# A change to a kernel

A Trainium2 kernel in raw Bass. Each change is traced through the code before it is run; then its result is given, and at the end why.

## The inputs

From the reference program:

~~~python
D_MODEL = 1024
BATCH = 1
SEQ = 128
DEPTH = 1
DEC_BATCH = 1
DEC_SEQ = 1024
PAST_LEN = 128
GRID_W = 64
N_DIR = 2
N_DN_HEADS = 8
DN_HEAD_DIM = 128
D_DN = N_DN_HEADS * DN_HEAD_DIM
D_RG = 1024
N_RG_BLOCKS = 8
RG_BLOCK = D_RG // N_RG_BLOCKS
D_MIX = D_DN + D_RG
CONV_W = 4
CONV_PAD_L = 2
CONV_PAD_R = CONV_W - 1 - CONV_PAD_L
CHUNK = 64
RG_C = 8.0
EPS = 1e-6
OFF_Z = 3 * D_DN
OFF_B = 4 * D_DN
OFF_A = OFF_B + N_DIR * N_DN_HEADS
OFF_RX = OFF_A + N_DIR * N_DN_HEADS
OFF_RG = OFF_RX + D_RG
D_IN = OFF_RG + D_RG
kernel_name = 'hybrid_deltanet_rglru_diffusion_step'
_drawn_inputs = setup_inputs
def setup_inputs(seed: int = 0) -> dict:
    key = jax.random.key(seed)
    ks = jax.random.split(key, 23)
    f32 = jnp.float32
    nrm = lambda k, shape, s: s * jax.random.normal(k, shape, f32)
    L = DEPTH
    dt = jnp.exp(jax.random.uniform(ks[14], (L, N_DIR, N_DN_HEADS), f32, math.log(1e-3), math.log(1e-1)))
    u = jax.random.uniform(ks[22], (L, N_DIR, D_RG), f32, 0.9, 0.999)
    log_sig = jnp.log(u) / RG_C
    return {
        'x_prompt': nrm(ks[0], (BATCH, SEQ, D_MODEL), 1.0),
        'x_sample': nrm(ks[1], (DEC_BATCH, DEC_SEQ, D_MODEL), 1.0),
        'state_delta': nrm(ks[2], (DEC_BATCH, L, N_DIR, N_DN_HEADS, DN_HEAD_DIM, DN_HEAD_DIM), 0.3),
        'state_rglru': nrm(ks[3], (DEC_BATCH, L, N_DIR, D_RG), 0.5),
        'c': nrm(ks[4], (DEC_BATCH, D_MODEL), 1.0),
        'c_ctx': nrm(ks[5], (D_MODEL,), 1.0),
        'ada_w': nrm(ks[6], (L, D_MODEL, 3 * D_MODEL), D_MODEL ** -0.5),
        'ada_b': nrm(ks[7], (L, 3 * D_MODEL), 0.02),
        'pre_norm_w': 1.0 + nrm(ks[8], (L, D_MODEL), 0.02),
        'post_norm_w': 1.0 + nrm(ks[9], (L, D_MODEL), 0.02),
        'w_in': nrm(ks[10], (L, D_MODEL, D_IN), D_MODEL ** -0.5),
        'w_out': nrm(ks[11], (L, D_MIX, D_MODEL), D_MIX ** -0.5),
        'dn_conv_w': nrm(ks[12], (L, CONV_W, 3 * D_DN), CONV_W ** -0.5),
        'dn_a_log': jnp.log(jax.random.uniform(ks[13], (L, N_DIR, N_DN_HEADS), f32, 1.0, 16.0)),
        'dn_dt_bias': dt + jnp.log(-jnp.expm1(-dt)),
        'dn_norm_w': 1.0 + nrm(ks[15], (L, DN_HEAD_DIM), 0.02),
        'rg_conv_w': nrm(ks[16], (L, CONV_W, D_RG), CONV_W ** -0.5),
        'rg_conv_b': nrm(ks[17], (L, D_RG), 0.01),
        'rg_w_r': nrm(ks[18], (L, N_DIR, N_RG_BLOCKS, RG_BLOCK, RG_BLOCK), RG_BLOCK ** -0.5),
        'rg_b_r': nrm(ks[19], (L, N_DIR, D_RG), 0.01),
        'rg_w_i': nrm(ks[20], (L, N_DIR, N_RG_BLOCKS, RG_BLOCK, RG_BLOCK), RG_BLOCK ** -0.5),
        'rg_b_i': nrm(ks[21], (L, N_DIR, D_RG), 0.01),
        'rg_lam': log_sig - jnp.log(-jnp.expm1(log_sig)),
    }
def setup_inputs(seed=0):
    import zlib
    import numpy as np
    out = dict(_drawn_inputs(seed))
    spreads = {}
    factors = {'state_delta': 4.599,
     'state_rglru': 5.957,
     'post_norm_w': 15.892,
     'dn_norm_w': 27.297,
     'rg_conv_b': 3.656,
     'rg_b_r': 44.057,
     'rg_b_i': 8.0}
    for name, (base, spread) in spreads.items():
        noise = np.random.default_rng([zlib.crc32(name.encode()), seed]).standard_normal(out[name].shape)
        drawn = base * np.exp(spread * noise) if base else spread * noise
        out[name] = __import__('jax').numpy.asarray(drawn.astype(out[name].dtype))
    for name, factor in factors.items():
        out[name] = (out[name] * factor).astype(out[name].dtype)
    return out
~~~

## The kernel

This version passes the check below. Parts that the changes do not touch are left out, as marked.

~~~python
import math
from contextlib import ExitStack
import numpy as np
import concourse.bass as bass
from concourse import mybir
ALU = mybir.AluOpType
ACT = mybir.ActivationFunctionType
AX = mybir.AxisListType
F32 = mybir.dt.float32
F32R = mybir.dt.float32r
P = 128
D = 1024
KT = D // P
HEADS = 8
NCH = 9
# ... lines 16 to 19 left out
GROUPS = [(0, 386), (386, 384), (770, 384)]
DIRS = 2
INST = DIRS * NCH
OFF_B = 4 * D
OFF_RX = OFF_B + 4 * HEADS
OFF_RG = OFF_RX + D
EPS = 1e-6
MASKED = -1e30
BLK = 32
# ... lines 29 to 38 stand in the diff
    def __init__(self, sem, before, per_head):
        self.sem, self.before, self.per_head = sem, before, per_head
    def at(self, head, n):
        return head * self.per_head + (self.before + n)
# ... lines 43 to 48 left out
        self.engine, self.sem, self.n = engine, sem, 0
# ... lines 50 to 61 left out
def hybrid_layer(nc, x_prompt, x_sample, state_delta, state_rglru, c, c_ctx, ada_w, ada_b, pre_norm_w,
# ... lines 63 to 66 left out
    with ctx:
        def sem(name):
            return ctx.enter_context(nc.semaphore(name))
# ... lines 70 to 81 left out
        with ExitStack() as plain:
            hT, w_raw, w_hi = (plain.enter_context(nc.sbuf_tensor(n, [P, sizes[of]], kind))
                               for n, of, kind in (("hT", "hT", F32), ("w_raw", "w", F32), ("w_hi", "w_hi", F32R)))
            arena = plain.enter_context(nc.sbuf_tensor("arena", [P, total - FIRST], F32))
        with ExitStack() as split:
            hT_lo, w_lo, _, hT_hi = (split.enter_context(nc.sbuf_tensor(n, [P, sizes[of]], F32R))
                                     for n, of in (("hT_lo", "hT"), ("w_lo", "w"), ("w_gap", "w_hi"), ("hT_hi", "hT_hi")))
        with nc.sbuf_tensor("wo", [P, W_WORDS], F32) as wo:
# ... lines 90 to 92 left out
        with nc.sbuf_tensor("ot", [P, OT_WORDS], F32) as ot:
# ... lines 94 to 96 left out
        at, off = {}, 0
# ... lines 98 to 105 left out
        w_raw = w_raw[:, :].rearrange("p (s k n) -> p s k n", s=2, k=KT)
        w_lo, w_hi = (t[:, :].rearrange("p (s k n) -> p s k n", s=2, k=KT) for t in (w_lo, w_hi))
        raw = view("raw").rearrange("p (j t) -> p j t", j=2)
# ... lines 109 to 123 left out
        RA, RB, RC, RH = (view("rg", i * TW, TW) for i in range(4))
# ... lines 125 to 128 left out
        ident = view("ident")
# ... lines 130 to 135 left out
        colsA, colsB = view("colsA"), view("colsB")
# ... lines 137 to 159 left out
        rconvw = colsA[:, 96:128].rearrange("p (j t) -> p j t", j=4)
        B_C, B_PRE, B_CB, B_BR, B_BI, B_LAM, B_ST, B_NW, B_AB, B_ROWS = 0, 16, 24, 32, 48, 64, 80, 96, 97, 113
        base = [at["hT_hi"]]
# ... lines 163 to 169 stand in the diff
        mod_row = view("Zt", 0, 512)
        assert base[0] <= at["Zt"]
        square_out = view("rg", 3 * TW, D)
        base[0] = at["nmat"]
        G_rows = early(2 * TOK).rearrange("p (d t) -> p d t", d=2)
        baT = early(TW)
        N_SP = NCH * 16 + 16
        sp_y, sp_e, sp_z, sp_z2, sp_p, sp_r = (early(N_SP) for _ in range(6))
        assert base[0] <= at["sub"]
        dt_bias, a_log = small[:, 56:72], small[:, 72:88]
        mod_ab = small[:, 0:32].rearrange("p (s k) -> p s k", s=4)
        silu_c = small[:, 32:48].rearrange("p (s k) -> p s k", s=2)
        scale_sum = small[:, 88:104].rearrange("p (s k) -> p s k", s=2)
        x_ss = hc[:, 0:NCH]
        base[0] = W_WORDS
        adaw_gate = early(KT * D).rearrange("p (k n) -> p k n", k=KT)
        silu_c_late = early(16).rearrange("p (s k) -> p s k", s=2)
        assert base[0] <= at["kq"]
        gate_row = vT[0:2, 0:D]
        banks = [ctx.enter_context(nc.psum_tensor(f"bank{i}", [P, 512], F32)) for i in range(8)]
        scr_G = nc.dram_tensor("scr_G", (DIRS, HEADS, TOK), F32, kind="Internal").ap()
        scr_o = nc.dram_tensor("scr_o", (2 * HEADS, P, TOK), F32, kind="Internal").ap()
# ... lines 192 to 198 stand in the diff
        mod_row_made_v, mod_row_made_a, mod_turned = sem("mod_row_made_v"), sem("mod_row_made_a"), sem("mod_turned")
        silu_c_stored, gate_in, gate_done, gate_row_made, gate_stored = (
            sem(n) for n in ("silu_c_stored", "gate_in", "gate_done", "gate_row_made", "gate_stored"))
# ... lines 202 to 205 left out
        x_normed, x_turned, h_made_v, h_made_a = sem("x_normed"), sem("x_turned"), sem("h_made_v"), sem("h_made_a")
        h_modded_v, h_modded_a = sem("h_modded_v"), sem("h_modded_a")
        ba_done, baT_made, ba_turned, ba_made = sem("ba_done"), sem("baT_made"), sem("ba_turned"), sem("ba_made")
        h_hi_made, h_lo_made = sem("h_hi_made"), sem("h_lo_made")
# ... lines 210 to 214 left out
        w_loaded = [Count(sem("w_loaded0"), 4, 3), Count(sem("w_loaded1"), 5, 3)]
        w_hi_made = Count(sem("w_hi_made"), 9, 6)
        w_lo_made = Count(sem("w_lo_made"), 9, 6)
        projected = Count(sem("projected"), 24, 18)
        proj_taken = Count(sem("proj_taken"), 24, 18)
# ... lines 220 to 292 left out
        gate_post = early(2 * D).rearrange("p (b n) -> p b n", b=2)
        post_b = y_junk = early(D)
        assert base[0] <= at["ident"]
        y_ss = hc[:, 271:279]
        SECTION = {"z": 3 * D, "gate": OFF_RG, "k": D, "q": 0, "v": 2 * D, "rx": OFF_RX}
# ... lines 298 to 309 left out
        def blk(q):
            return slice(BLK * q, BLK * q + BLK)
        def diagonals(d):
            return (block_in, block_T) if d else (block_T, block_in)
        def head_part(d, first=0, n=NCH):
            return slice(NCH * d + first, NCH * d + first + n)
        HALVES = (slice(0, 64), slice(64, P))
        PARTS = ((0, 5), (5, 4))
        JOIN_BANKS = ((2, 4), (3, 5))
        SCORE_BANKS = (5, 6, 7, 2, 3)
        block = ctx.enter_context(nc.Block())
        @block.sync
        def _(sp):
            sp.dma_start(rowsA[0:96, :], dn_conv_w[0].rearrange("j (t p) -> (j t) p", p=P)).then_inc(rows_in, 16)
            sp.dma_start(rowsA[96:128, :], rg_conv_w[0].rearrange("j (t p) -> (j t) p", p=P)).then_inc(rows_in, 16)
            for first, src in ((B_C, c_ctx.rearrange("(k p) -> k p", p=P)), (B_C + 8, c[0].rearrange("(k p) -> k p", p=P)),
                               (B_PRE, pre_norm_w[0].rearrange("(k p) -> k p", p=P)),
# ... lines 327 to 331 left out
                               (B_NW, dn_norm_w), (B_AB, ada_b[0, 0:2 * D].rearrange("(k p) -> k p", p=P))):
# ... lines 333 to 336 left out
            for half in range(2):
                sp.dma_start(pos_col_in[64 * half:64 * half + 64, :], pos_col).then_inc(pos_in, 16)
            for t in range(1, NCH):
# ... lines 340 to 353 stand in the diff
            sp.dma_start(scr_c, silu_c.rearrange("p s k -> p (s k)")).then_inc(silu_c_stored, 16)
            def load_x(buf, xs, ps, tile, s):
                sp.dma_start(xs[:, buf], x_sample[0, bd(P * tile, P), :]).then_inc(s[buf], 16)
                for half in range(2):
                    sp.dma_start(ps[64 * half:64 * half + 64, buf, 0:512],
                                 pos_row[bd(2 * tile + half, 1), :].to_broadcast([64, 512])).then_inc(s[buf], 16)
            sp.wait_ge(ba_done, 1)
            load_w(1, w_tile("q", 0))
            sp.wait_ge(projected.sem, 3)
            load_w(0, w_tile("rx", 0))
            sp.wait_ge(projected.sem, 6)
            load_w(1, w_tile("v", 0))
            g_rows = Zt.rearrange("p (d c) i -> p d (c i)", d=2)
            def load_rows(head):
                for d in range(DIRS):
                    sp.dma_start(g_rows[:, d], scr_G[d, bd(head, 1), :].to_broadcast([P, TOK])).then_inc(decay_in.sem, 16)
# ... lines 370 to 376 left out
            def load_tile(j, b):
                sp.wait_ge(projected.sem, projected.at(b, 3 * j - 3))
# ... lines 379 to 385 left out
            sp.wait_ge(projected.sem, 9)
            load_w(0, w_tile("k", 1))
            sp.wait_ge(projected.sem, 12)
# ... lines 389 to 408 left out
            sp.wait_ge(projected.sem, projected.prev(h, 18))
            sp.wait_ge(proj_taken.sem, proj_taken.prev(h, 12))
            sp.wait_ge(silu_c_stored, 16)
            sp.dma_start(silu_c_late.rearrange("p s k -> p (s k)"), scr_c).then_inc(gate_in, 16)
            sp.dma_start(gate_row, ada_b[0:1, 2 * D:].to_broadcast([2, D])).then_inc(gate_in, 16)
            for q, s in enumerate((gate_in, w_out_in[0])):
                sp.dma_start(adaw_gate[:, 4 * q:4 * q + 4, :],
                             ada_w[0, 512 * q:512 * q + 512, 2 * D:].rearrange("(k p) n -> p k n", p=P)).then_inc(s, 16)
# ... lines 417 to 441 left out
            for s in range(2):
                sp.dma_start(gate_post[:, s], scr_gate[s:s + 1, :].to_broadcast([P, D])).then_inc(post_in, 16)
            sp.dma_start(post_b, post_norm_w.to_broadcast([P, D])).then_inc(post_in, 16)
            for half in range(2):
                sp.dma_start(pos_col_res[64 * half:64 * half + 64, :], pos_col).then_inc(post_in, 16)
# ... lines 447 to 474 left out
        def _(gp):
# ... lines 476 to 488 left out
            for n in range(1, NCH):
                gp.wait_ge(x_loaded[n], 16)
                gp.tensor_tensor(x_in[:, n, 512:], x_in[:, n, 512:], pos_col_in, ALU.add).then_inc(pos_col_added, 1)
# ... lines 492 to 495 left out
            gp.wait_ge(ada_done, 4)
            gp.memset(raw[:, :, 0:2], 0.0).then_inc(raw_cleared, 1)
            gp.memset(raw[:, :, RAW - 1:], 0.0).then_inc(raw_cleared, 1)
# ... lines 499 to 502 left out
            def head_col(n, to, head):
                gp.tensor_copy(hcv[to], chv[n][:, bd(head, 1)].rearrange("p a d c -> p (a d) c")).then_inc(head_cols_made.sem, 1)
# ... lines 505 to 554 left out
            def residual(buf, n):
                gp.wait_ge(xr_in[buf], n)
                for half, add in enumerate((pos_row_res[:, buf], pos_col_res)):
                    cc = slice(512 * half, 512 * half + 512)
                    gp.tensor_tensor(x_res[:, buf, cc], x_res[:, buf, cc], add, ALU.add).then_inc(xr_added, 1)
# ... lines 560 to 563 left out
        def _(pe):
            pe.wait_ge(consts_made, 1)
            pe.wait_ge(rows_in, 16 * 12)
            pe.transpose(banks[6][:, 0:P], rowsA, ident).then_inc(cols_turned, 1)
            pe.transpose(banks[7][:, 0:B_ROWS], rowsB[0:B_ROWS, :], ident[0:B_ROWS, 0:B_ROWS]).then_inc(cols_turned, 1)
# ... lines 569 to 573 left out
            def turn_x(n):
                pe.wait_ge(x_normed, n + 1)
                for half in range(2):
                    if n >= 2:
                        pe.wait_ge((h_made_v, h_made_a)[half], n - 1)
                    for k in range(4):
# ... lines 580 to 592 stand in the diff
            pe.wait_ge(silu_c_made, 1)
            for i in range(1, NCH + 2):
                if i + 1 < NCH:
# ... lines 596 to 631 stand in the diff
                    n = 3 * tile + g
                    if n >= 2:
                        pe.wait_ge(proj_taken.sem, n - 1)
                    for k in range(KT):
                        mm = split_product(banks[n % 2][:, 0:w], k == 0, k == KT - 1, tile % 2, k, slice(o, o + w))
                    mm.then_inc(projected.sem, 1)
            def project(first, count, b):
                for u in range(first, first + count):
                    j, g, k = u // 24, u % 24 // 8, u % 8
                    n = u // 8
                    if u % 24 == 0:
                        pe.wait_ge(w_lo_made.sem, w_lo_made.at(b, j + 1))
                    if k == 0:
# ... lines 645 to 650 left out
                        else:
                            pe.wait_ge(proj_taken.sem, proj_taken.at(b, n - 1))
                    o, w = GROUPS[g]
                    unread = b == HEADS - 2 and TILES[j][1] == 2
                    if not unread or k == KT - 1:
                        mm = split_product(proj_bank(n)[:, 0:w], unread or k == 0, k == KT - 1, j % 2, k, slice(o, o + w))
# ... lines 657 to 673 stand in the diff
            G_ps = banks[3][:, 0:NCH * 16].rearrange("p (c n) -> p c n", n=16)
            for d in range(DIRS):
                pe.matmul(G_ps[:, :, 8 * d:8 * d + 8], tri[:, d], g[:, :, 8 * d:8 * d + 8], start=True, stop=True)\
                  .then_inc(G_summed, 1)
# ... lines 678 to 689 left out
            def turn(src, to):
                for n, bank in enumerate(to):
                    for i in range(3):
                        ch = 3 * n + i
                        mm = pe.transpose(banks[bank][:, P * i:P * i + P], src[:, col(ch):col(ch) + P], ident)
# ... lines 695 to 701 left out
            def gate(i, b):
                d, of_input, (o, n) = i // 6, i % 6 // 3, GROUPS[i % 3]
                if i < 2:
                    pe.wait_ge(proj_taken.sem, proj_taken.at(b, 13 + i))
# ... lines 706 to 762 left out
            def join32(b):
                pe.wait_ge(Q_taken.sem, Q_taken.at(b, 4))
                for c in range(NCH):
                    for d in range(DIRS):
                        for n in range(2):
                            k, r = 2 * n + d, 2 * n + 1 - d
                            bank, diagonal = banks[JOIN_BANKS[d][n]], diagonals(d)[0][blk(r), NCH * d + c, :]
# ... lines 770 to 826 left out
            def scan(b, last=False):
# ... lines 828 to 838 left out
                for step in range(NCH):
                    chunk = (step, step if step == 0 else NCH - step)
                    if step:
# ... lines 842 to 856 left out
                        if last and step == 2:
                            pe.wait_ge(gate_in, 16 * 3)
                            pe.wait_ge(proj_taken.sem, proj_taken.prev(b, 18))
# ... lines 860 to 886 left out
                    if step == 0:
                        later_gate(10, b)
                        pe.wait_ge(proj_taken.sem, proj_taken.prev(b, 18))
# ... lines 890 to 920 left out
            for i, k in enumerate(K_ORDER):
                if i == 4:
                    turn_o(HEADS - 1)
                if i == 12:
                    pe.wait_ge(oz_made.sem, oz_made.at(HEADS - 1, 4))
                    pe.wait_ge(rg_scanned.sem, rg_scanned.at(HEADS - 1, 7))
                    pe.transpose(banks[7][0:16, 0:P], hc[:, 244:260], ident).then_inc(states_turned, 1)
# ... lines 928 to 932 left out
                for half in range(2):
                    mm = out_product(0, half, k, i == 0, i == 15)
# ... lines 935 to 939 left out
            out_tile(0, 8)
        @block.scalar
        def _(act):
# ... lines 943 to 948 stand in the diff
                        act.wait_ge(x_loaded[0], 16)
                    else:
                        act.wait_ge(x_added, i)
# ... lines 952 to 956 left out
                    act.activation(x_ss[:, i - 1:i], x_ss[:, i - 1:i], ACT.Sqrt).then_inc(x_rooted, 1)
                if i >= 3:
                    n = i - 3
# ... lines 960 to 974 stand in the diff
            def modulate(g, k):
# ... lines 976 to 1001 stand in the diff
                act.wait_ge(projected.sem, projected.at(b, n + 1))
                if j < 4:
                    if g == 0:
                        act.wait_ge(conv_done.sem, conv_done.at(b, j + 1))
                    act.activation(raw[:, j % 2, 2 + o:2 + o + w], proj_bank(n)[:, 0:w], ACT.Copy).then_inc(proj_taken.sem, 1)
                else:
# ... lines 1008 to 1011 left out
                    act.activation((sz, sg)[j - 4][:, o:o + w], proj_bank(n)[:, 0:w], ACT.Copy).then_inc(proj_taken.sem, 1)
# ... lines 1013 to 1015 left out
            high_w(1, 32)
            act.wait_ge(ba_made, 1)
            act.activation(cols["beta"], ba[:, :, 0:16], ACT.Exp, scale=-1.0).then_inc(sp_exped, 1)
            act.wait_ge(sp_ready, 2)
            own(act.activation(sp_e, sp_y, ACT.Abs))
            act.activation(sp_e, sp_e, ACT.Exp, scale=-1.0).then_inc(sp_exped, 1)
# ... lines 1022 to 1031 left out
            act.activation(kT, RA, ACT.Silu, scale=2.0).then_inc(silued.sem, 1)
# ... lines 1033 to 1035 left out
            act.activation(qT, RB, ACT.Silu, scale=2.0).then_inc(silued.sem, 1)
# ... lines 1037 to 1058 left out
            def take_gate(i, b):
                d, of_input, (o, n) = i // 6, i % 6 // 3, GROUPS[i % 3]
                to, bias = (RC, bi_h) if of_input else (late_rate if d else RA, br_h)
# ... lines 1062 to 1064 left out
            def gain_root(d, b):
                act.wait_ge(rg_u_made.sem, rg_u_made.at(b, d + 1))
                act.activation(RB, RB, ACT.Sqrt, scale=0.25).then_inc(rg_root.sem, 1)
            def phase_a(b, first=False):
                for n in range(3):
                    act.wait_ge(turned.sem, turned.next(b, n + 1))
                    ps = banks[2 + n]
                    act.activation(ktok[:, 3 * n:3 * n + 3], ps[:, 0:3 * P].rearrange("p (c d) -> p c d", d=P),
                                   ACT.Copy).then_inc(turn_taken.sem, 1)
# ... lines 1074 to 1088 left out
                act.wait_ge(proj_taken.sem, proj_taken.at(b, 6))
                act.wait_ge(rg_out_made.sem, rg_out_made.at(b, 1))
                act.activation(v_conv, raw[:, 1, 0:TW], ACT.Copy, scale=convw[:, 0, bd(b + 17, 1)]).then_inc(v_begun.sem, 1)
                take_projection(6, b)
                act.wait_ge(scores_taken.sem, scores_taken.next(b, 28))
                for q in range(4):
                    act.activation(block_in[blk(q), 0:NCH, :], nmat[blk(q), 0:NCH, blk(q)], ACT.Copy).then_inc(block_copied.sem, 1)
# ... lines 1096 to 1102 left out
                act.activation(v_conv, v_conv, ACT.Silu, scale=2.0).then_inc(silued.sem, 1)
# ... lines 1104 to 1108 left out
                for n in range(3):
                    act.wait_ge(turned.sem, turned.next(b, 3 + n + 1))
                    for i in range(3):
                        c1 = 3 * n + i
                        act.activation(vtok[:, c1], banks[2 + n][:, P * i:P * i + P], ACT.Copy,
                                       scale=hcc["rkinv"][:, c1:c1 + 1]).then_inc(turn_taken.sem, 1)
# ... lines 1115 to 1137 left out
            def joins(b, last=False):
                def place_Zt(d):
                    act.wait_ge(unblocked.sem, unblocked.at(b, d + 1))
                    m = head_part(d)
                    for q in (2 * d, 2 * d + 1):
                        act.activation(Zt[blk(q), m, blk(q)], diagonals(d)[1][blk(q), m, :], ACT.Copy).then_inc(Zt_placed.sem, 1)
                def take_join32(d):
                    m = head_part(d)
                    for n in range(2):
                        k, r, bank = 2 * n + d, 2 * n + 1 - d, banks[JOIN_BANKS[d][n]]
                        act.wait_ge(dZ_done.sem, dZ_done.at(b, 2 * d + n + 1))
                        act.activation(Z[blk(k), m, blk(r)], bank[blk(k), 0:NCH * BLK].rearrange("p (c i) -> p c i", i=BLK),
                                       ACT.Copy).then_inc(dZ_taken.sem, 1)
                        if n == d:
                            act.activation(Zt[blk(r), m, blk(k)], bank[blk(r), 0:NCH * BLK].rearrange("p (c i) -> p c i", i=BLK),
                                           ACT.Copy).then_inc(dZ_taken.sem, 1)
# ... lines 1154 to 1182 left out
                act.activation(RB, late_rate, ACT.Tanh, scale=nc8_h[:, 1:2], bias=nc8_h[:, 1:2]).then_inc(rg_t_made.sem, 1)
                act.wait_ge(rg_t_made.sem, rg_t_made.at(b, 4))
                act.activation(late_rate, late_rate, ACT.Exp, scale=c8_h[:, 1:2], bias=c8_h[:, 1:2]).then_inc(rg_t_made.sem, 1)
# ... lines 1186 to 1189 left out
            def scan(b, last=False):
                done = [0, 0]
# ... lines 1192 to 1225 left out
                if not last:
                    act.wait_ge(conv_done.sem, conv_done.at(b, 1))
                    act.wait_ge(KS_done.sem, KS_done.at(b, 16))
                    act.activation(kT, k_conv, ACT.Silu, scale=2.0).then_inc(silued.sem, 1)
# ... lines 1230 to 1232 left out
                    act.activation(qT, q_conv, ACT.Silu, scale=2.0).then_inc(silued.sem, 1)
# ... lines 1234 to 1242 left out
            def high_rows(part, loaded):
                act.wait_ge(ot_in[0], loaded)
                act.activation(rows_of(ot_hi, 0, part), rows_of(ot, 0, part), ACT.Copy).then_inc(ot_hi_made, 1)
            def high_wo(i):
                k = K_ORDER[i]
                act.wait_ge(w_out_in[k // 4], 16 if k // 4 else 32)
                act.activation(wo_hi[:, k], wo[:, k], ACT.Copy).then_inc(wo_hi_made, 1)
# ... lines 1250 to 1254 left out
            def first_decay(b):
                act.wait_ge(gate_tanh.sem, gate_tanh.next(b, 3))
                act.activation(RB, RA, ACT.Tanh, scale=nc8_h[:, 0:1], bias=nc8_h[:, 0:1]).then_inc(rg_t_made.sem, 1)
                act.wait_ge(rg_t_made.sem, rg_t_made.next(b, 1))
                act.activation(RA, RA, ACT.Exp, scale=c8_h[:, 0:1], bias=c8_h[:, 0:1]).then_inc(rg_t_made.sem, 1)
# ... lines 1260 to 1270 left out
            def high_part(buf, n, loaded):
                act.wait_ge(ot_in[buf], loaded)
                if not isinstance(n, int) or n >= 2:
                    act.wait_ge(y_done, n - 1)
                act.activation(ot_hi[:, buf], ot[:, buf], ACT.Copy).then_inc(ot_hi_made, 1)
            def y_tile(buf, n):
                act.wait_ge(y_done, n + 1)
                for half in range(2):
                    if not (isinstance(n, int) and n == 0 and half == 0):
                        act.wait_ge(y_squared, 2 * n + half)
                    act.activation(y_junk[:, 512 * half:512 * half + 512], banks[2 * buf + half][:, :], ACT.Square,
                                   accum_out=y_ss[:, 4 * buf + half:4 * buf + half + 1]).then_inc(y_squared, 1)
# ... lines 1283 to 1303 left out
        def _(dve):
# ... lines 1305 to 1307 left out
            dve.tensor_copy(colsB[:, 0:B_ROWS], banks[7][:, 0:B_ROWS]).then_inc(cols_made, 1)
            dve.wait_ge(c_tanh, 1)
            c_cols = colsB[:, 0:16].rearrange("p (s k) -> p s k", s=2)
            own(dve.scalar_tensor_tensor(silu_c, silu_c, 1.0, c_cols, ALU.add, ALU.mult))
            dve.tensor_scalar(silu_c, silu_c, 0.5, None, ALU.mult).then_inc(silu_c_made, 1)
            dve.tensor_copy(row_pick.rearrange("p (r q) -> p r q", q=64), ident[:, 0:16].unsqueeze(2).to_broadcast([P, 16, 64]))\
               .then_inc(row_pick_made, 1)
            own(dve.tensor_scalar(colsB[:, B_AB + 8:B_AB + 16], colsB[:, B_AB + 8:B_AB + 16], 1.0, None, ALU.add))
            own(dve.tensor_scalar(colsA[:, 0:96], colsA[:, 0:96], 0.5, None, ALU.mult))
            own(dve.tensor_scalar(colsB[:, B_NW:B_NW + 1], colsB[:, B_NW:B_NW + 1], -1.0, None, ALU.mult))
            own(dve.tensor_scalar(hc[:, 180:212], colsB[:, B_BR:B_BR + 32], 0.5, None, ALU.mult))
            id4 = ident.rearrange("p (q m) -> p q m", q=4)
# ... lines 1320 to 1325 stand in the diff
                    dve.wait_ge(pos_row_put, i)
                    dve.tensor_tensor(x_in[:, i, 0:512], x_in[:, i, 0:512], banks[1 + i % 2][:, :], ALU.add).then_inc(x_added, 1)
                if 1 <= i <= NCH:
                    dve.wait_ge(x_squared, i)
                    dve.tensor_scalar(x_ss[:, i - 1:i], x_ss[:, i - 1:i], 1.0 / D, EPS, ALU.mult, ALU.add).then_inc(x_meaned, 1)
# ... lines 1331 to 1334 left out
                    dve.tensor_scalar(x_in[:, n], x_in[:, n], x_ss[:, n:n + 1], None, ALU.mult).then_inc(x_normed, 1)
                if i >= 3:
                    n = i - 3
# ... lines 1338 to 1381 stand in the diff
            dve.wait_ge(consts_in, 32)
            dve.tensor_scalar(sp_y[:, NCH * 16:], colsB[:, B_LAM:B_LAM + 16], -1.0, None, ALU.mult).then_inc(sp_ready, 1)
            dve.wait_ge(ba_turned, 1)
# ... lines 1385 to 1387 left out
            dve.tensor_tensor(by_tok(sp_y), ba[:, :, 16:32], dt_bias.unsqueeze(1).to_broadcast([P, NCH, 16]), ALU.add)\
               .then_inc(sp_ready, 1)
            low_w(1, 3)
            dve.wait_ge(sp_exped, 3)
            own(dve.tensor_scalar(sp_z, sp_e, 2.0, None, ALU.add))
# ... lines 1393 to 1396 left out
            for n in (13, 11, 9, 7, 5, 3):
                own(dve.scalar_tensor_tensor(sp_p, sp_p, 1.0 / n, sp_z2, ALU.add, ALU.mult))
            own(dve.scalar_tensor_tensor(sp_p, sp_p, 1.0, sp_z, ALU.add, ALU.mult))
            own(dve.tensor_scalar(sp_r, sp_y, 0.0, None, ALU.max))
            own(dve.scalar_tensor_tensor(sp_r, sp_p, 2.0, sp_r, ALU.mult, ALU.add))
            dve.scalar_tensor_tensor(by_tok(sp_e), by_tok(sp_r), -1.0, a_log.unsqueeze(1).to_broadcast([P, NCH, 16]),
# ... lines 1403 to 1422 left out
            def conv_first(j, dest):
                dve.wait_ge(proj_taken.sem, 3 * j + 3)
# ... lines 1425 to 1432 left out
            dve.tensor_tensor(cols["edec"], cols["tot"], cols["cum"], ALU.subtract).then_inc(G_exp_in, 1)
# ... lines 1434 to 1455 left out
            def rg_piece(what, d, b):
                if what == "u":
                    dve.wait_ge(rg_t_made.sem, rg_t_made.at(b, 3 * d + 3))
                    dve.scalar_tensor_tensor(RB, RC, 1.0, RB, ALU.add, ALU.mult).then_inc(rg_u_made.sem, 1)
                elif what == "ix":
                    dve.wait_ge(gate_tanh.sem, gate_tanh.at(b, 6 * d + 6))
                    dve.scalar_tensor_tensor(RC, RC, 1.0, xf, ALU.add, ALU.mult).then_inc(rg_ix_made.sem, 1)
# ... lines 1463 to 1482 left out
                elif what == "sum":
                    dve.tensor_copy(st_rg[:, 1, bd(b, 1)], RC[:, 0:1]).then_inc(rg_scanned.sem, 1)
                    dve.wait_ge(rg_scanned.sem, rg_scanned.at(b, 7))
                    dve.scalar_tensor_tensor(RH, RH, 1.0, RC, ALU.mult, ALU.add).then_inc(rg_out_made.sem, 1)
# ... lines 1487 to 1796 left out
~~~

## The check

Each version is built for the chip and then run in the instruction-level simulator with its race detector on. The run must end, and the outputs must be finite and agree with the reference within bounds. A version can fail by a data race, a semaphore race, a deadlock, NaN or inf, wrong values, a read of memory that it has not written, or a refusal by the build. The simulator fills memory that was never written with NaN and refuses most reads of bytes that still belong to an earlier tile.

## Change 1, to the kernel above

~~~diff
--- before.py
+++ after.py
@@ -29,10 +29,15 @@
 SQ = BLK * BLK
 SCAN_FILLS = [5, 3, 5, 5, 4, 4, 4, 3, 3]
 IN_SCAN = sum(SCAN_FILLS)
-MOD_V = 5
+HALF_K = KT // 2
+MOD_V = HALF_K // 2
 SEGMENTS = [[(0, 0, P), (1, P + GAP, 2 * P)], [(1, P + GAP + 2 * P, 3 * P)], [(1, P + GAP + 5 * P, 3 * P)]]
-def parts_before(g, per_part):
-    return per_part * sum(len(seg) for seg in SEGMENTS[:g])
+def pieces(segments):
+    return sum(len(seg) for seg in segments)
+def modded(half, g, i):
+    return MOD_V * (half * pieces(SEGMENTS) + pieces(SEGMENTS[:g])) + len(SEGMENTS[g]) * (i + 1)
+def split_h(half, g, i):
+    return HALF_K * (half * len(GROUPS) + g) + i + 1
 def col(c):
     return 0 if c == 0 else GAP + P * c
 class Count:
@@ -163,7 +168,7 @@
         def early(n):
             base[0] += n
             return arena[:, base[0] - FIRST - n:base[0] - FIRST]
-        adaw = early(KT * 2 * D).rearrange("p (k n) -> p k n", k=KT)
+        adaw = early(KT * 2 * D).rearrange("p (h k n) -> p h k n", h=2, k=KT)
         x_in = early(NCH * D).rearrange("p (b n) -> p b n", b=NCH)
         pos_row_in, pos_col_in, row_pick = early(D // 2), early(D // 2), early(D)
         rowsA, rowsB = early(P), early(P)
@@ -192,7 +197,7 @@
         scr_gate = nc.dram_tensor("scr_gate", (2, D), F32, kind="Internal").ap()
         scr_c = nc.dram_tensor("scr_c", (P, 16), F32, kind="Internal").ap()
         rows_in, consts_in, pos_in = sem("rows_in"), sem("consts_in"), sem("pos_in")
-        ada_in = [sem(f"ada_in{k}") for k in range(KT)]
+        ada_in = [[sem(f"ada_in{half}{pair}") for pair in range(KT // 2)] for half in range(2)]
         consts_made = sem("consts_made")
         cols_turned, cols_made, silu_c_made = sem("cols_turned"), sem("cols_made"), sem("silu_c_made")
         ada_done, scale_summed, mod_made = sem("ada_done"), sem("scale_summed"), sem("mod_made")
@@ -340,14 +345,15 @@
                 sp.dma_start(x_in[:, t], x_sample[0, P * (t - 1):P * t, :]).then_inc(x_loaded[t], 16)
             def load_w(slot, src):
                 sp.dma_start(w_raw[:, slot], src).then_inc(w_loaded[slot].sem, 16)
-            def load_ada(k):
-                sp.dma_start(adaw[:, k, :], ada_w[0, k * P:(k + 1) * P, 0:2 * D]).then_inc(ada_in[k], 16)
-            for k in range(6):
-                load_ada(k)
+            def load_ada(half, first, last):
+                for k in range(first, last):
+                    halves = ada_w[0, k * P:(k + 1) * P, 0:2 * D].rearrange("p (s h n) -> p s h n", s=2, h=2)
+                    sp.dma_start(adaw[:, half, k].rearrange("p (s n) -> p s n", s=2), halves[:, :, half]).then_inc(ada_in[half][k // 2], 16)
+            load_ada(0, 0, KT)
             load_w(1, w_in2[:, OFF_B:OFF_B + P].rearrange("(k p) n -> p k n", p=P))
-            load_ada(6)
-            load_ada(7)
+            load_ada(1, 0, 4)
             load_w(0, w_tile("k", 0))
+            load_ada(1, 4, KT)
             sp.dma_start(dt_bias, dn_dt_bias.rearrange("l d h -> l (d h)").to_broadcast([P, 16])).then_inc(consts_in, 16)
             sp.dma_start(a_log, dn_a_log.rearrange("l d h -> l (d h)").to_broadcast([P, 16])).then_inc(consts_in, 16)
             sp.wait_ge(silu_c_made, 1)
@@ -580,13 +586,22 @@
                         mm = pe.transpose(banks[4 + 2 * (n % 2) + half][:, P * k:P * k + P],
                                           x_in[:, n, P * (4 * half + k):P * (4 * half + k) + P], ident)
                     mm.then_inc(x_turned, 1)
-            def ada_rows(k):
-                pe.wait_ge(ada_in[k], 16)
-                for j in range(4):
-                    mm = pe.matmul(banks[0][32 * j:32 * j + 2, :], silu_c[:, :, k], adaw[:, k, 512 * j:512 * j + 512],
+            def ada_rows(half, k):
+                pe.wait_ge(ada_in[half][k // 2], 32)
+                for n in range(2):
+                    j = 2 * n + half
+                    mm = pe.matmul(banks[0][32 * j:32 * j + 2, :], silu_c[:, :, k], adaw[:, half, k, 512 * n:512 * n + 512],
                                    start=(k == 0), stop=(k == KT - 1))
                     if k == KT - 1:
                         mm.then_inc(ada_done, 1)
+            def turn_mod(half):
+                pe.wait_ge(mod_row_made_v, half + 1)
+                pe.wait_ge(mod_row_made_a, half + 1)
+                for n in range(2):
+                    r = slice(32 * (2 * n + half), 32 * (2 * n + half) + 2)
+                    for m in range(4):
+                        mm = pe.transpose(banks[(3, 1)[half]][:, 8 * n + 2 * m:8 * n + 2 * m + 2], mod_row[r, P * m:P * m + P], ident[r, r])
+                mm.then_inc(mod_turned, 1)
             pe.wait_ge(row_pick_made, 1)
             pe.wait_ge(pos_in, 48)
             put_pos_row(1)
@@ -596,36 +611,31 @@
                     put_pos_row(i + 1)
                 if i >= 2:
                     turn_x(i - 2)
-                if i >= 5:
-                    ada_rows(i - 5)
-            for k in range(NCH - 3, KT):
-                ada_rows(k)
-            for j in range(4):
-                pe.wait_ge(mod_row_made_v if j < 2 else mod_row_made_a, j % 2 + 1)
-                if j == 3:
-                    pe.wait_ge(h_made_v, NCH)
-                r = slice(32 * j, 32 * j + 2)
-                for m in range(4):
-                    mm = pe.transpose(banks[1 + j][:, 2 * m:2 * m + 2], mod_row[r, P * m:P * m + P], ident[r, r])
-                mm.then_inc(mod_turned, 1)
+                if 5 <= i <= 8:
+                    ada_rows(0, 2 * i - 10)
+                    ada_rows(0, 2 * i - 9)
+            turn_mod(0)
+            for k in range(4):
+                ada_rows(1, k)
             def split_product(out, first, last, slot, k, cols):
                 pe.matmul(out, w_hi[:, slot, k], hT_hi[:, k, cols], start=first, stop=False)
                 pe.matmul(out, w_hi[:, slot, k], hT_lo[:, k, cols], start=False, stop=False)
                 return pe.matmul(out, w_lo[:, slot, k], hT_hi[:, k, cols], start=False, stop=last)
-            def project_ba(g):
+            def project_ba(half, g):
                 o, n = GROUPS[g]
-                for k in range(KT):
-                    pe.wait_ge(h_lo_made, KT * g + k + 1)
+                for i in range(HALF_K):
+                    k = HALF_K * half + i
+                    pe.wait_ge(h_lo_made, split_h(half, g, i))
                     mm = split_product(banks[5 + g][:, 0:n], k == 0, k == KT - 1, 1, k, slice(o, o + n))
-                if g == 2:
+                if half == 1 and g == 2:
                     mm.then_inc(ba_done, 1)
-            def project_k(g):
+            def project_k(half, g):
                 o, w = GROUPS[g]
-                if g == 2:
-                    pe.wait_ge(proj_taken.sem, 1)
-                for k in range(KT):
-                    mm = split_product(banks[g % 2][:, 0:w], k == 0, k == KT - 1, 0, k, slice(o, o + w))
-                mm.then_inc(projected.sem, 1)
+                for i in range(HALF_K):
+                    k = HALF_K * half + i
+                    mm = split_product(banks[2 + g][:, 0:w], k == 0, k == KT - 1, 0, k, slice(o, o + w))
+                if half == 1:
+                    mm.then_inc(projected.sem, 1)
             def project_first(tile):
                 pe.wait_ge(w_lo_made.sem, tile + 2)
                 for g, (o, w) in enumerate(GROUPS):
@@ -657,17 +667,27 @@
                     if k == KT - 1:
                         mm.then_inc(projected.sem, 1)
             pe.wait_ge(w_lo_made.sem, 1)
-            project_ba(0)
+            project_ba(0, 0)
+            for k in range(4, KT):
+                ada_rows(1, k)
             pe.wait_ge(w_lo_made.sem, 2)
-            project_k(0)
-            project_ba(1)
-            project_ba(2)
-            project_k(1)
+            project_k(0, 0)
+            project_ba(0, 1)
+            turn_mod(1)
+            project_k(0, 1)
+            project_ba(0, 2)
+            project_k(0, 2)
+            project_ba(1, 0)
+            project_k(1, 0)
+            project_ba(1, 1)
+            project_ba(1, 2)
+            project_k(1, 1)
             pe.wait_ge(baT_made, 3)
+            pe.wait_ge(proj_taken.sem, 1)
             for ch in range(NCH):
                 mm = pe.transpose(banks[2][:, 32 * ch:32 * ch + 32], baT[0:32, col(ch):col(ch) + P], ident[0:32, 0:32])
             mm.then_inc(ba_turned, 1)
-            project_k(2)
+            project_k(1, 2)
             project_first(1)
             pe.wait_ge(g_made, 1)
             g = sp_e[:, 0:NCH * 16].rearrange("p (c n) -> p c n", n=16)
@@ -943,6 +963,13 @@
             own = Chain(act, a_own)
             act.wait_ge(cols_made, 2)
             act.activation(silu_c, colsB[:, 0:16].rearrange("p (s k) -> p s k", s=2), ACT.Tanh, scale=0.5).then_inc(c_tanh, 1)
+            def high_w(slot, loaded):
+                act.wait_ge(w_loaded[slot].sem, loaded)
+                act.activation(w_hi[:, slot], w_raw[:, slot], ACT.Copy).then_inc(w_hi_made.sem, 1)
+            def take_mod_row(half):
+                act.wait_ge(ada_done, 2 * half + 2)
+                r = slice(32 * (2 + half), 32 * (2 + half) + 2)
+                act.activation(mod_row[r, :], banks[0][r, :], ACT.Copy).then_inc(mod_row_made_a, 1)
             for i in range(NCH + 3):
                 if i < NCH:
                     if i == 0:
@@ -960,15 +987,11 @@
                     act.wait_ge(x_turned, 2 * n + 2)
                     act.activation(hT[:, 4:8, col(n):col(n) + P],
                                    banks[5 + 2 * (n % 2)][:, :].rearrange("p (k t) -> p k t", k=4), ACT.Copy).then_inc(h_made_a, 1)
-            def high_w(slot, loaded):
-                act.wait_ge(w_loaded[slot].sem, loaded)
-                act.activation(w_hi[:, slot], w_raw[:, slot], ACT.Copy).then_inc(w_hi_made.sem, 1)
-            high_w(1, 16)
-            for j in (2, 3):
-                act.wait_ge(ada_done, j + 1)
-                r = slice(32 * j, 32 * j + 2)
-                act.activation(mod_row[r, :], banks[0][r, :], ACT.Copy).then_inc(mod_row_made_a, 1)
-            act.wait_ge(mod_made, 3)
+                if i == NCH:
+                    high_w(1, 16)
+                if i == NCH + 1:
+                    take_mod_row(0)
+            act.wait_ge(mod_made, 2)
             act.wait_ge(h_made_a, NCH)
             act.wait_ge(h_made_v, NCH)
             act.wait_ge(consts_made, 1)
@@ -976,26 +999,33 @@
                 for s, o, w in SEGMENTS[g]:
                     act.activation(hT[:, k, o:o + w], hT[:, k, o:o + w], ACT.Identity, bias=mod_ab[:, 2 + s, k:k + 1],
                                    scale=mod_ab[:, s, k:k + 1]).then_inc(h_modded_a, 1)
-            def high_h(g, k):
+            def high_h(half, g, i):
                 o, w = GROUPS[g]
-                if k < MOD_V:
-                    act.wait_ge(h_modded_v, parts_before(g, MOD_V) + len(SEGMENTS[g]) * (k + 1))
+                k = HALF_K * half + i
+                if i < MOD_V:
+                    act.wait_ge(h_modded_v, modded(half, g, i))
                 else:
-                    act.wait_ge(h_modded_a, parts_before(g, KT - MOD_V) + len(SEGMENTS[g]) * (k - MOD_V + 1))
+                    act.wait_ge(h_modded_a, modded(half, g, i - MOD_V))
                 act.activation(hT_hi[:, k, o:o + w], hT[:, k, o:o + w], ACT.Copy).then_inc(h_hi_made, 1)
-            for g in range(len(GROUPS)):
-                for k in range(KT):
-                    high_h(g, k)
-                    if k + MOD_V < KT:
-                        modulate(g, k + MOD_V)
-                if g == 0:
-                    high_w(0, 16)
+            for half in range(2):
+                if half == 1:
+                    act.wait_ge(mod_made, 4)
+                for g in range(len(GROUPS)):
+                    modulate(g, HALF_K * half + 2)
+                    high_h(half, g, 0)
+                    modulate(g, HALF_K * half + 3)
+                    for i in range(1, HALF_K):
+                        high_h(half, g, i)
+                    if half == 0 and g == 0:
+                        high_w(0, 16)
+                    if half == 0 and g == 1:
+                        take_mod_row(1)
             act.wait_ge(consts_in, 32)
             act.activation(a_log, a_log, ACT.Exp).then_inc(sp_exped, 1)
             def take_first(n):
                 o, w = GROUPS[n % 3]
                 act.wait_ge(projected.sem, n + 1)
-                act.activation(raw[:, n // 3 % 2, 2 + o:2 + o + w], banks[n % 2][:, 0:w], ACT.Copy).then_inc(proj_taken.sem, 1)
+                act.activation(raw[:, n // 3 % 2, 2 + o:2 + o + w], banks[2 + n if n < 3 else n % 2][:, 0:w], ACT.Copy).then_inc(proj_taken.sem, 1)
             def take_projection(n, b):
                 j, g = n // 3, n % 3
                 o, w = GROUPS[g]
@@ -1320,6 +1350,26 @@
             for to, first in ((pf, 0), (pb, NCH)):
                 own(dve.tensor_reduce(to, id4[:, :, first:first + NCH], AX.XY, ALU.add))
                 own(dve.tensor_scalar(to, to, -1.0, None, ALU.mult))
+            def low_w(slot, made):
+                dve.wait_ge(w_hi_made.sem, made)
+                dve.tensor_tensor(w_lo[:, slot], w_raw[:, slot], w_hi[:, slot].bitcast(F32), ALU.subtract)\
+                   .then_inc(w_lo_made.sem, 1)
+            def take_mod_row(half):
+                dve.wait_ge(ada_done, 2 * half + 1)
+                r = slice(32 * half, 32 * half + 2)
+                dve.tensor_copy(mod_row[r, :], banks[0][r, :]).then_inc(mod_row_made_v, 1)
+            both = lambda first, n=8: colsB[:, first:first + n].unsqueeze(1).to_broadcast([P, 2, n])
+            def make_mod(half):
+                dve.wait_ge(mod_turned, half + 1)
+                ks = slice(HALF_K * half, HALF_K * half + HALF_K)
+                turned_mod = banks[(3, 1)[half]][:, 0:16].rearrange("p (n m s) -> p n s m", n=2, s=2)
+                dve.tensor_tensor(scale_sum[:, :, ks], turned_mod[:, 1], both(B_AB + 8 + HALF_K * half, HALF_K), ALU.add)\
+                   .then_inc(scale_summed, 1)
+                dve.tensor_tensor(mod_ab[:, 2:4, ks], turned_mod[:, 0], both(B_AB + HALF_K * half, HALF_K), ALU.add)\
+                   .then_inc(mod_made, 1)
+                dve.wait_ge(scale_summed, half + 1)
+                dve.tensor_tensor(mod_ab[:, 0:2, ks], scale_sum[:, :, ks], both(B_PRE + HALF_K * half, HALF_K), ALU.mult)\
+                   .then_inc(mod_made, 1)
             for i in range(NCH + 3):
                 if 1 <= i < NCH:
                     dve.wait_ge(x_loaded[i], 16)
@@ -1338,44 +1388,36 @@
                     dve.wait_ge(x_turned, 2 * n + 1)
                     dve.tensor_copy(hT[:, 0:4, col(n):col(n) + P], banks[4 + 2 * (n % 2)][:, :].rearrange("p (k t) -> p k t", k=4))\
                        .then_inc(h_made_v, 1)
-            def low_w(slot, made):
-                dve.wait_ge(w_hi_made.sem, made)
-                dve.tensor_tensor(w_lo[:, slot], w_raw[:, slot], w_hi[:, slot].bitcast(F32), ALU.subtract)\
-                   .then_inc(w_lo_made.sem, 1)
-            low_w(1, 1)
-            for j in (0, 1):
-                dve.wait_ge(ada_done, j + 1)
-                r = slice(32 * j, 32 * j + 2)
-                dve.tensor_copy(mod_row[r, :], banks[0][r, :]).then_inc(mod_row_made_v, 1)
-            both = lambda first, n=8: colsB[:, first:first + n].unsqueeze(1).to_broadcast([P, 2, n])
-            for j in range(4):
-                dve.wait_ge(mod_turned, j + 1)
-                turned_mod = banks[1 + j][:, 0:8].rearrange("p (m s) -> p s m", s=2)
-                to, done = (mod_ab[:, 2:4], mod_made) if j < 2 else (scale_sum, scale_summed)
-                half = slice(4 * (j % 2), 4 * (j % 2) + 4)
-                dve.tensor_tensor(to[:, :, half], turned_mod, both(B_AB + 4 * j, 4), ALU.add).then_inc(done, 1)
-            dve.wait_ge(scale_summed, 2)
-            dve.tensor_tensor(mod_ab[:, 0:2], scale_sum, both(B_PRE), ALU.mult).then_inc(mod_made, 1)
-            dve.wait_ge(mod_made, 3)
+                if i == NCH + 1:
+                    take_mod_row(0)
+                    low_w(1, 1)
+            make_mod(0)
+            dve.wait_ge(mod_made, 2)
             dve.wait_ge(h_made_v, NCH)
             def modulate(g, k):
                 for s, o, w in SEGMENTS[g]:
                     dve.tensor_scalar(hT[:, k, o:o + w], hT[:, k, o:o + w], mod_ab[:, s, k:k + 1], mod_ab[:, 2 + s, k:k + 1],
                                       ALU.mult, ALU.add).then_inc(h_modded_v, 1)
-            def low_h(g, k):
+            def low_h(half, g, i):
                 o, w = GROUPS[g]
-                dve.wait_ge(h_hi_made, KT * g + k + 1)
+                k = HALF_K * half + i
+                dve.wait_ge(h_hi_made, split_h(half, g, i))
                 dve.tensor_tensor(hT_lo[:, k, o:o + w], hT[:, k, o:o + w], hT_hi[:, k, o:o + w].bitcast(F32),
                                   ALU.subtract).then_inc(h_lo_made, 1)
-            for g in range(len(GROUPS)):
-                for k in range(MOD_V - 2):
-                    modulate(g, k)
-                for k in range(KT):
-                    low_h(g, k)
-                    if k < 2:
-                        modulate(g, MOD_V - 2 + k)
-                if g == 0:
-                    low_w(0, 2)
+            for half in range(2):
+                if half == 1:
+                    dve.wait_ge(mod_made, 4)
+                for g in range(len(GROUPS)):
+                    for i in range(MOD_V):
+                        modulate(g, HALF_K * half + i)
+                    for i in range(HALF_K):
+                        low_h(half, g, i)
+                    if half == 0 and g == 0:
+                        low_w(0, 2)
+                    if half == 0 and g == 1:
+                        take_mod_row(1)
+                if half == 0:
+                    make_mod(1)
             dve.wait_ge(ba_done, 1)
             for g, (o, n) in enumerate(GROUPS):
                 dve.tensor_copy(baT[0:32, o:o + n], banks[5 + g][0:32, 0:n]).then_inc(baT_made, 1)
~~~

### Trace

1. The hunks, in order.
- Constants: `MOD_V` goes from 5 to 2, `HALF_K` is 4; `modded` and `split_h` are new semaphore formulas.
- `adaw` becomes (h k n): the same 16384 words.
- `ada_in`: 2×4 semaphores in place of 8.
- sync: `load_ada(half, first, last)`, two DMAs per semaphore; `load_w` calls are interleaved differently.
- PE: `ada_rows(half, k)`; `turn_mod(half)` into bank 3, then bank 1; `project_ba` and `project_k` split by half; k moves from banks 0 and 1 to banks 2, 3, 4; the projection order changes, with a new `proj_taken` wait.
- ACT: `high_w(1, 16)` and `take_mod_row(0)` move into the x loop; the split loop runs by halves; `take_first` reads banks 2 to 4 for n < 3.
- DVE: `low_w(1, 1)` and `take_mod_row(0)` move into the loop; `make_mod` is new; the low loop runs by halves.

2. Is the ada data laid out as it is read? The source view (s h n) has s=2, h=2, n=512; `halves[:, :, half]` is [P,2,512] and lands in `adaw[:, half, k]`, 1024 words. PE uses `j = 2 * n + half` with columns `512 * n`: j=0 shift low, j=1 shift high, j=2 scale low, j=3 scale high, which is the old meaning of j. Each `ada_in[half][pair]` gets 16 from k=2·pair and 16 from k=2·pair+1; the only wait is for 32, the full sum. It cannot be met by a part.

3. `ada_done`: half 0, k=7 raises it to 1 (j=0) and 2 (j=2); half 1 gives 3 (j=1) and 4 (j=3). DVE waits `2 * half + 1`, 1 and 3, and reads rows 0 and 32. ACT waits 2 and 4 and reads rows 64 and 96. All match. At value 1 DVE reads quadrant 0 while PE may still write quadrant 2 of bank 0; the Trainium skill's PSUM page measures different quadrants of one bank as clean. Does `ada_rows(1, 0)` with start=True spoil half 0? Its zero region is bank 0 × quadrants 1 and 3, and `turn_mod(0)` ahead of it already waited for both copies.

4. `adaw` starts at `at["hT_hi"]`, so `hT_hi` lies over it. Does an early `hT_hi` write destroy ada weights still to be read? The groups end at 1154 columns, so with that row length k=0..3 covers words 0 to 4615. Half 0 of adaw is 0 to 8191, consumed before `mod_made` reaches 2. Half 1 of adaw is 8192 to 16383, untouched by those writes, and its pending DMAs are disjoint too. k=4..7 covers 4616 to 9231 and does overlap half 1, but ACT has `act.wait_ge(mod_made, 4)` first, which follows `ada_done` 4. The new h-major layout closes this.

5. `hT_lo` lies over `hT`. `low_h` subtracts in place over one k and one group; the other half's k rows are unaffected. Half 1 DVE modulates k=4,5, which ACT evacuated. Who orders that? DVE has passed `dve.wait_ge(h_hi_made, ...)` for half 0, and ACT issued those copies after `act.wait_ge(h_made_a, NCH)`. ACT's k=2,3 come from DVE and ACT waits `h_made_v`. Closed.

6. Counts. `pieces(SEGMENTS)` is 4. In half 0, g=0 each engine adds 2 per k: `modded(0,0,0)=2`, `(0,0,1)=4`; g=1 gives 5, 6; g=2 gives 7, 8; half 1, g=0 starts at 8+2=10 and half 1, g=2 ends at 8+6+2=16. ACT's order is modulate k+2, high 0, modulate k+3, high 1..3, so its two modulations are issued before high 2 and 3. `split_h` gives 1 to 4, 5 to 8, 9 to 12, then 13 to 24, the issue order of both high and low and what `project_ba` waits for.

7. Loop moves. PE runs i=1..10; `ada_rows(0, 0..7)` falls at i=5..8. DVE and ACT call `take_mod_row(0)` at the end of i=10, needing only PE i=8. PE i=9, `turn_x(7)`, needs `h_made` 6, produced at i=8 of the other engines. The last `turn_x(8)` needs `h_made` 7, made at i=9. ACT's `high_w(1, 16)` at i=9 waits for a DMA alone, and DVE's `low_w(1, 1)` for that copy. No cycle.

8. The middle. PE: `turn_mod(0)`, `ada_rows(1,0..3)`, `project_ba(0,0)`, `ada_rows(1,4..7)`, `project_k(0,0)`, `project_ba(0,1)`, `turn_mod(1)`. DVE and ACT take row half 1 after their g=1 work; `ada_done` 3 and 4 need nothing of g=1, while `project_ba(0,1)` needs only g=1 lows, issued before the take. `make_mod(1)` follows g=2 and waits `mod_turned` 2, which PE can reach without g=2. Then `mod_made` 4 releases both engines. The slot-0 load needed by `w_lo_made` 2 has only the `pos_row_cleared` wait ahead of it on the sync queue, and GpSimd's first memset meets that without a wait. No deadlock.

9. `make_mod`: PE writes column 8n+2m+s, and the view (n m s) reads that. `turned_mod[:, 1]` is [P,2,4], scale; bias columns `B_AB + 8 + 4*half` fit. Half 1 writes `mod_ab` columns 4 to 7 while ACT may read 0 to 3: disjoint. One PSUM input per DVE instruction is legal.

10. Banks. Bank 3 gets `turn_mod(0)`, then `project_k(0,1)`; that comes after `project_ba(0,1)`, whose lows follow `make_mod(0)` and its `mod_made` wait. Bank 1 was last read by DVE for pos rows, before `mod_row_made_v` 2. Bank 2's pos-row reads precede the lows; bank 4's and banks 5 to 7's x evacuations precede the modulation. Groups held open over both halves have separate banks, so no start clears another's bits. Bank 2 is rewritten by the ba transposes after `proj_taken` 1, i.e. `take_first(0)`, whose `projected` 1 comes from the earlier `project_k(1, 0)`. `G_ps` in bank 3 follows `project_first(1)`, whose n=5 waits `proj_taken` 4, past n=1. `project_first` n=3 uses bank 1 after `make_mod(1)`; n=4 uses bank 0, long read.

11. Weights: `ba_done` comes on the last `project_ba(1,2)` product, so slot 1 is free for reload; `projected` 3 still means all of k. The `raw` memsets wait `ada_done` 4, still the final adaw read and after all `turn_x`.

12. One more PE question: `turn_mod` now sends transposes from partitions 32·half and 64+32·half into one bank, where each j once had its own. The PSUM page warns that different row tiles must not write one bank at once. The four transposes of n=0 and those of n=1 have no wait between them. On silicon that is a hazard. PE matmuls complete in program order per the TensorE page, columns are disjoint, and both n are read only after the last one. Whether the check's simulator flags two PE writes of one queue is not stated, so this stays open as a possible B.

13. Forecast: counts, layout and bank reuse close. The riskiest access is `hT_hi` over half-1 `adaw`, closed by `act.wait_ge(mod_made, 4)`. The residual doubt is the row-tile sharing in step 12. A pass is the likelier result.

Verdict before the run: it passes the check (chance of passing: 77 in 100).

### Result

The version failed with a data race.

~~~text
PsumBankConflict: PSUM bank conflict (core 0): PE WRITE(bank3) and the earlier PE WRITE(bank3) both use PSUM bank 3, partitions 0-31, and nothing orders them: the earlier instruction is PE instruction #102 and engine PE is only synchronized with PE instructions through #90. PSUM collision: two Tensor Engine matmuls from different row tiles (stationary operands at SBUF partitions 0 and 64, tiling mode 32x128) write the same PSUM bank quadrant (partitions 0-127 and 0-127) without ordering. The PE array runs different row tiles of one tiling mode concurrently; on trn2 this is NRT error 1004 (PSUM_COLLISION) at 4 or more fp32 columns per matmul and silently wrong sums at 1-2 columns.
Prior Instruction I-719 :  PE Matmult out=[dt.float32@bank3_set+6:[[512, 128], [1, 2]]] in=[dt.float32@arena_set+39422:[[39848, 2], [1, 2]], dt.float32@arena_set+29090:[[39848, 2], [1, 128]]] start_tensor_calc=True stop_tensor_calc=True is_transpose=True tile_size=(32, 128) tile_position=(0, 0) 
Current Instruction I-720 :  PE Matmult out=[dt.float32@bank3_set+8:[[512, 128], [1, 2]]] in=[dt.float32@arena_set+2589758:[[39848, 2], [1, 2]], dt.float32@arena_set+2578978:[[39848, 2], [1, 128]]] start_tensor_calc=True stop_tensor_calc=True is_transpose=True tile_size=(32, 128) tile_position=(64, 0) 
~~~

## Trying a fix

Step 12 left exactly this open: I-719 is the last `n=0` transpose of `turn_mod(0)`, row tile 0, and I-720 the first `n=1` transpose, row tile 64, both into bank 3. `turn_mod(1)` repeats it in bank 1 from partitions 32 and 96.

~~~diff
--- before.py
+++ after.py
@@ -601,5 +601,5 @@
                     r = slice(32 * (2 * n + half), 32 * (2 * n + half) + 2)
                     for m in range(4):
-                        mm = pe.transpose(banks[(3, 1)[half]][:, 8 * n + 2 * m:8 * n + 2 * m + 2], mod_row[r, P * m:P * m + P], ident[r, r])
+                        mm = pe.transpose(banks[3 - 2 * half - n][:, 2 * m:2 * m + 2], mod_row[r, P * m:P * m + P], ident[r, r])
                 mm.then_inc(mod_turned, 1)
             pe.wait_ge(row_pick_made, 1)
@@ -1363,8 +1363,8 @@
                 dve.wait_ge(mod_turned, half + 1)
                 ks = slice(HALF_K * half, HALF_K * half + HALF_K)
-                turned_mod = banks[(3, 1)[half]][:, 0:16].rearrange("p (n m s) -> p n s m", n=2, s=2)
-                dve.tensor_tensor(scale_sum[:, :, ks], turned_mod[:, 1], both(B_AB + 8 + HALF_K * half, HALF_K), ALU.add)\
+                turned_mod = [banks[3 - 2 * half - n][:, 0:8].rearrange("p (m s) -> p s m", s=2) for n in range(2)]
+                dve.tensor_tensor(scale_sum[:, :, ks], turned_mod[1], both(B_AB + 8 + HALF_K * half, HALF_K), ALU.add)\
                    .then_inc(scale_summed, 1)
-                dve.tensor_tensor(mod_ab[:, 2:4, ks], turned_mod[:, 0], both(B_AB + HALF_K * half, HALF_K), ALU.add)\
+                dve.tensor_tensor(mod_ab[:, 2:4, ks], turned_mod[0], both(B_AB + HALF_K * half, HALF_K), ALU.add)\
                    .then_inc(mod_made, 1)
                 dve.wait_ge(scale_summed, half + 1)
~~~

Each row tile gets its own bank: 3 and 2 for half 0, 1 and 0 for half 1. Bank 2's position rows are read before `mod_row_made_v` 1, and `project_k(0, 0)` follows `make_mod(0)` through `h_lo_made`. Bank 0's copies precede the second `turn_mod`; `project_first` returns to banks 1 and 0 after `make_mod(1)`. Counts stay. The remaining risk is a later fault that this stop hid, so a pass is likely. Chance of passing: 85 in 100.

The patched version passed the check.

The run confirms that a bank per row tile removes the conflict and that no further fault stood behind it in the check; the patched version was not run on a chip. The patch cures the fault: no two row tiles of a half share a bank, and no wait was added. It gives up only the packing into one bank per half. The hunk's half-1 banks were not tested alone.

## Why change 1 failed

The Trainium skill's PSUM page gives the rule that decides the case: different row tiles may not write one bank × quadrant at the same time, and software has to order them. Disjoint columns do not help.

The old loop used `banks[1 + j]`, one bank per j, which protected these lines before the change.

A chip would likely be harmed too. The PSUM page measures silently wrong sums at 1-2 columns, and each transpose here writes 2 columns.

The trace in hindsight. Step 12 named the right place and the right warning, then left it "open as a possible B", and step 13 forecast a pass. The wrong move was setting "PE matmuls complete in program order" and "columns are disjoint" against the warning. Order of completion does not keep two row tiles from writing at the same time, and the PSUM page counts a collision by bank and quadrant, not by address.

The printed code showed it: `for n in range(2)` moves `r` to another row tile, with one bank and no wait between the two n. The sharing stands in that loop on every pass, so ranking it in step 13 as residual doubt, behind `hT_hi` over `adaw`, was also wrong.

The bank recount in step 10 holds for its own question, reuse over time. It did not ask which row tiles write a bank together.

To carry over. When a change merges small PE transposes or matmuls into fewer PSUM banks, list each stationary operand's start partition: writes from different row tiles of one tiling mode to one bank × quadrant conflict without a wait or an explicit drain between them, whatever their columns or issue order; separate banks are one cure.
